# A change to a kernel

A Trainium2 kernel in raw Bass. Each change is traced through the code before it is run; then its result is given, and at the end why.

## The inputs

From the reference program:

~~~python
D_MODEL = 1024
BATCH = 1
SEQ = 2048
DEPTH = 1
DEC_BATCH = 1
DEC_SEQ = 1024
PAST_LEN = 128
MIX_WIDTH = D_MODEL
A_HEADS = 4
A_HEAD_DIM = MIX_WIDTH // 8
A_WIDTH = A_HEADS * A_HEAD_DIM
B_GROUPS = 4
B_GROUP_DIM = MIX_WIDTH // 8
B_WIDTH = B_GROUPS * B_GROUP_DIM
POOL_WINDOWS = (2, 4, 8, 16)
D_FF = ((8 * D_MODEL // 3 + 255) // 256) * 256
EPS = 1e-6
kernel_name = 'hybrid_fourier_pool_encoder'
_drawn_inputs = setup_inputs
def setup_inputs(seed: int = 0) -> dict:
    key = jax.random.key(seed)
    ks = jax.random.split(key, 16)
    f32 = jnp.float32
    def nrm(k, shape, fan_in):
        return jax.random.normal(k, shape, f32) * (fan_in ** -0.5)
    return {
        'x_prompt': jax.random.normal(ks[0], (BATCH, SEQ, D_MODEL), f32),
        'x_sample': jax.random.normal(ks[1], (DEC_BATCH, DEC_SEQ, D_MODEL), f32),
        'norm1_g': 1.0 + 0.02 * jax.random.normal(ks[2], (DEPTH, D_MODEL), f32),
        'w_in': nrm(ks[3], (DEPTH, D_MODEL, MIX_WIDTH), D_MODEL),
        'w_fourier': nrm(ks[4], (DEPTH, A_HEADS, A_HEAD_DIM, A_HEAD_DIM), A_HEAD_DIM),
        'w_pool': nrm(ks[5], (DEPTH, B_GROUPS, B_GROUP_DIM, B_GROUP_DIM), B_GROUP_DIM),
        'pool_scale': 1.0 + 0.02 * jax.random.normal(ks[6], (DEPTH, B_WIDTH), f32),
        'w_out': nrm(ks[7], (DEPTH, MIX_WIDTH, D_MODEL), MIX_WIDTH),
        'norm2_g': 1.0 + 0.02 * jax.random.normal(ks[8], (DEPTH, D_MODEL), f32),
        'w_gate': nrm(ks[9], (DEPTH, D_MODEL, D_FF), D_MODEL),
        'w_up': nrm(ks[10], (DEPTH, D_MODEL, D_FF), D_MODEL),
        'w_down': nrm(ks[11], (DEPTH, D_FF, D_MODEL), D_FF),
        'normf_g': 1.0 + 0.02 * jax.random.normal(ks[12], (D_MODEL,), f32),
    }
def setup_inputs(seed=0):
    import zlib
    import numpy as np
    out = dict(_drawn_inputs(seed))
    spreads = {}
    factors = {'norm1_g': 4.09, 'pool_scale': 5.19, 'norm2_g': 13.121, 'normf_g': 8.335}
    for name, (base, spread) in spreads.items():
        noise = np.random.default_rng([zlib.crc32(name.encode()), seed]).standard_normal(out[name].shape)
        drawn = base * np.exp(spread * noise) if base else spread * noise
        out[name] = __import__('jax').numpy.asarray(drawn.astype(out[name].dtype))
    for name, factor in factors.items():
        out[name] = (out[name] * factor).astype(out[name].dtype)
    return out
~~~

## The kernel

This version passes the check below. Parts that the changes do not touch are left out, as marked.

~~~python
from contextlib import ExitStack
import numpy as np
import concourse.bass as bass
from concourse import mybir
F32 = mybir.dt.float32
F32R = mybir.dt.float32r
ALU = mybir.AluOpType
ACT = mybir.ActivationFunctionType
P = 128
D = 1024
KT = D // P
SEQS = (2048, 1024)
TOKENS = sum(SEQS)
HALF = 512
EPS = 1e-6
HEADS = 4
# ... lines 17 to 21 left out
DMA = 16
# ... lines 23 to 38 left out
def fourier_tables():
    places, width = table_places()
    table = np.zeros((P, width))
    def put(key, rows_by_cols):
        rows, cols = rows_by_cols.shape
        for t in range(rows // P):
            table[:, places[key] + t * cols:places[key] + (t + 1) * cols] = rows_by_cols[t * P:(t + 1) * P]
# ... lines 46 to 55 left out
    channel = np.concatenate([np.cos(angle), np.sin(angle)], axis=1) / np.sqrt(P)
    return table.astype(np.float32), channel.astype(np.float32)
# ... lines 58 to 66 left out
    lo = ctx.enter_context(nc.sbuf_tensor(f"{name}_lo", shape, F32R))
    return lo, nc.alloc_sbuf_tensor_at(f"{name}_raw", shape, F32, offset=at)
class Ahead:
    def __init__(self, nc, ctx):
# ... lines 71 to 85 stand in the diff
        self.tab_loaded = sem("tab_loaded")
        self.z_loaded = sem("zh_loaded0")
        self.w_out_loaded = [sem(f"wout_loaded{i}") for i in range(KT)]
        self.y_loaded = sem("y_loaded")
        at = nc.sbuf_usable_end // 32 * 32
        self.end = at
        at -= 4 * 4 * D
        self.z_out = sb("z_out", [P, 4, HALF], F32, self.end - 4 * 4 * HALF)
        self.zy1 = sb("zy1", [P, HEADS * SEQS[1]], F32, at)
        self.x1 = sb("x1", [P, 4, D], F32, at)
# ... lines 96 to 98 left out
        at = self.end - 2 * 4 * 4 * D
        self.h_out = sb("h_out", [P, 4, KT, P], F32, at)
        self.acc = sb("acc", [P, 8, D], F32, at)
        self.z_stored = [sem(f"z_stored{i}") for i in range(4)]
        self.y_stored = [sem(f"y_stored{i}") for i in range(2)]
        self.yb_stored = [sem(f"yb_stored{i}") for i in range(4)]
        self.x1_stored = [sem(f"x1_stored{i}") for i in range(4)]
        self.h_stored = [sem(f"h_stored{i}") for i in range(4)]
        sizes = {"h": 4 * KT * HALF, "w": 4 * D, "gain": 4 * KT}
# ... lines 108 to 113 left out
        for i in range(3):
            at -= sizes["w"]
            self.w_raw.append(sb(f"w_raw{i}", [P, D], F32, at))
# ... lines 117 to 120 left out
    def reserve_top(self, ctx, stage, size):
        ctx.enter_context(self.nc.sbuf_tensor(f"ahead_top_{stage}", [P, size // 4], F32, side="right"))
        assert self.nc.sbuf_top <= self.end - size
    def reserve(self, ctx, stage, above_tables):
        at = -(-self.nc.sbuf_base // 32) * 32
        assert at == self.bottom
        ctx.enter_context(self.nc.sbuf_tensor(f"ahead_{stage}", [P, (self.tables_bytes + above_tables) // 4], F32))
def three_products(pe, out, w_hi, w_lo, m_hi, m_lo, first, last):
    pe.matmul(out, w_hi, m_hi, start=first, stop=False)
    pe.matmul(out, w_hi, m_lo, start=False, stop=False)
    return pe.matmul(out, w_lo, m_hi, start=False, stop=last)
def refined_rstd(dve, chain, done, std, var, tmp, rstd):
    dve.reciprocal(tmp, std).then_inc(chain, 1)
    dve.wait_ge(chain, done + 1)
    dve.scalar_tensor_tensor(out=rstd, in0=tmp, scalar=-0.5, in1=tmp, op0=ALU.mult, op1=ALU.mult).then_inc(chain, 1)
    dve.wait_ge(chain, done + 2)
    dve.tensor_tensor(rstd, rstd, var, ALU.mult).then_inc(chain, 1)
# ... lines 138 to 144 stand in the diff
        ahead.reserve_top(ctx, "project_in", 4 * 4 * HALF)
        def sb(name, shape, dt=F32):
            return ctx.enter_context(nc.sbuf_tensor(name, shape, dt))
        def sem(name):
            return ctx.enter_context(nc.semaphore(name))
        w_hi = sb("win_hi", [P, KT, D], F32R)
        w_lo, w_raw = low_over_raw(nc, ctx, "win", [P, KT, D])
        xin = sb("xin", [P, 2, 4, D])
# ... lines 153 to 159 stand in the diff
        var = sb("var1", [P, 2, 4])
        std = sb("std1", [P, 2, 4])
        tmp = sb("tmp1", [P, 2, 4])
        rstd = sb("rstd1", [P, 2, 4])
        z_ps = [ctx.enter_context(nc.psum_tensor(f"z_ps{i}", [P, HALF], F32)) for i in range(4)]
        t_ps = [ctx.enter_context(nc.psum_tensor(f"t_ps{i}", [P, HALF], F32)) for i in range(4)]
# ... lines 166 to 170 left out
        w_ready = sem("win_ready")
# ... lines 172 to 175 left out
        xn_ready = sem("xn_ready1")
# ... lines 177 to 180 left out
        z_staged = sem("z_staged")
        z_stored = ahead.z_stored
        block = ctx.enter_context(nc.Block())
        @block.sync
        def _(sp):
# ... lines 186 to 191 stand in the diff
            sp.dma_start(gain[:, :], g1).then_inc(const_loaded, DMA)
# ... lines 193 to 207 stand in the diff
                first = isinstance(j, int) and j == 0
                if not first:
                    act.wait_ge(x_loaded[slot], n * DMA)
                for t in range(4):
# ... lines 212 to 215 left out
                    act.activation(junk[:, :], xin[:, slot, t, :], ACT.Square,
# ... lines 217 to 223 left out
            def stage_z(j, c, first=False):
                act.wait_ge(z_ready, j * KT + c + 1)
                if not (first and c < 4):
                    act.wait_ge(z_stored[c % 4], (j * 2 + c // 4) * DMA)
                act.activation(z_out[:, c % 4, :], z_ps[c % 4][:, :], ACT.Copy).then_inc(z_staged, 1)
            def step(j, n_next, slot, first=False):
                squares(j + 1, n_next, 1 - slot)
                before = 5 if first else 3
                for c in range(before):
                    stage_z(j, c, first)
                for k in range(max(KT - before, 4)):
                    for d in range(2 * k, min(2 * k + 2, KT)):
                        round_h(j + 1, 1 - slot, d)
                    if before + k < KT:
                        stage_z(j, before + k, first)
            squares(0, 0, 0)
            for d in range(KT):
                act.wait_ge(w_loaded[d], DMA)
                act.activation(w_hi[:, d, :], w_raw[:, d, :], ACT.Copy).then_inc(w_hi_done, 1)
# ... lines 243 to 252 left out
        def _(dve):
            def norm(j, slot):
                dve.wait_ge(squares_done, j * 4 + 4)
                dve.tensor_scalar(var[:, slot, :], sumsq[:, slot, :], 1.0 / D, EPS, ALU.mult, ALU.add).then_inc(var_ready, 1)
                dve.wait_ge(std_ready, j + 1)
                refined_rstd(dve, rstd_chain, j * 4, std[:, slot, :], var[:, slot, :], tmp[:, slot, :], rstd[:, slot, :])
                for t in range(4):
                    dve.tensor_scalar(xin[:, slot, t, :], xin[:, slot, t, :], rstd[:, slot, t:t + 1], None,
                                      ALU.mult).then_inc(xn_ready, 1)
            def rest_of_h(j, slot, d):
                dve.wait_ge(h_hi_done, j * KT + d + 1)
                dve.scalar_tensor_tensor(out=h_lo[:, slot, d, :], in0=t_ps[d % 4][:, :], scalar=gain[:, d:d + 1],
                                         in1=h_hi[:, slot, d, :].bitcast(F32), op0=ALU.mult,
                                         op1=ALU.subtract).then_inc(h_ready, 1)
            def step(j, slot):
                norm(j + 1, 1 - slot)
                for d in range(KT):
                    rest_of_h(j + 1, 1 - slot, d)
            norm(0, 0)
            dve.wait_ge(const_loaded, 2 * DMA)
            for d in range(KT):
                dve.wait_ge(w_hi_done, d + 1)
                dve.tensor_tensor(w_lo[:, d, :], w_raw[:, d, :], w_hi[:, d, :].bitcast(F32),
                                  ALU.subtract).then_inc(w_ready, 1)
                rest_of_h(0, 0, d)
            step(0, 0)
            with dve.Fori(0, (NJ - 2) // 2) as it:
                step(it * 2 + 1, 1)
                step(it * 2 + 2, 0)
        @block.tensor
        def _(pe):
            def transposes(j, slot, d, first=False):
                if d == 0:
                    pe.wait_ge(xn_ready, j * 4 + 4)
                if not (first and d < 4):
                    pe.wait_ge(h_ready, j * KT + d - 3)
                for t in range(4):
                    mm = pe.transpose(t_ps[d % 4][:, t * P:(t + 1) * P], xin[:, slot, t, d * P:(d + 1) * P], eye[:, :])
                mm.then_inc(transposed, 1)
            def product(slot, c, d):
                return three_products(pe, z_ps[c % 4][:, :], w_hi[:, d, c * P:(c + 1) * P], w_lo[:, d, c * P:(c + 1) * P],
                                      h_hi[:, slot, d, :], h_lo[:, slot, d, :], d == 0, d == KT - 1)
            def products(j, slot, c):
                pe.wait_ge(z_staged, j * KT + c - 3)
                for d in range(KT):
                    if c == 0:
                        pe.wait_ge(h_ready, j * KT + d + 1)
                    mm = product(slot, c, d)
                mm.then_inc(z_ready, 1)
            def step(j, slot, begin=0):
                before = 4 if begin else 2
                for c in range(begin, max(KT, before + 4)):
                    if c < KT:
                        products(j, slot, c)
                    if 0 <= c - before < 4:
                        transposes(j + 1, 1 - slot, 2 * (c - before))
                        transposes(j + 1, 1 - slot, 2 * (c - before) + 1)
# ... lines 310 to 312 left out
            for d in range(KT):
# ... lines 314 to 316 left out
                pe.wait_ge(w_ready, d + 1)
                for c in range(4):
                    mm = product(0, c, d)
                    if d == KT - 1:
                        mm.then_inc(z_ready, 1)
            step(0, 0, begin=4)
            with pe.Fori(0, (NJ - 2) // 2) as it:
                step(it * 2 + 1, 1)
# ... lines 325 to 337 stand in the diff
    NCOL = 4
    def plan(S):
        lv = levels(S)
# ... lines 341 to 358 left out
        for i, (f, part) in enumerate(tiles):
            M = next((M for M in lv if fold_at[M, part] <= f < fold_at[M, part] + M // 4 // P), BASE)
# ... lines 361 to 374 left out
    ch0 = [0, HEADS * len(plans[0]["groups"])]
    fold0 = [0, HEADS * plans[0]["folds"]]
    chain0 = [0, HEADS * plans[0]["chain"]]
    stage0 = [CREDIT, CREDIT + HEADS * plans[0]["stages"]]
    tok0 = [0, SEQS[0]]
    chunk0 = [0, HEADS * SEQS[0] // HALF]
# ... lines 381 to 384 left out
    BEGIN = 2
    PER_HEAD = len(chunks) // (2 * HEADS - BEGIN)
    def chunks_of(q, h):
        n = (q * HEADS + h - BEGIN) * PER_HEAD
        return range(n, n + PER_HEAD) if n >= 0 else range(0)
    RAW = TW // 4
    with ExitStack() as ctx:
        def sb(name, shape, dt=F32):
            return ctx.enter_context(nc.sbuf_tensor(name, shape, dt))
        def sem(name):
            return ctx.enter_context(nc.semaphore(name))
        ahead.reserve(ctx, "mix", 4 * HEADS * SMAX)
        ahead.reserve_top(ctx, "mix", ahead.yb_bytes)
        tab_lo, tab_raw, tab_loaded = ahead.tab_lo, ahead.tab_raw, ahead.tab_loaded
        tab_hi = sb("tab_hi", [P, TW], F32R)
        zys = [ahead.zy, ahead.zy1]
        folds = sb("folds", [P, NF, P])
        scratch = sb("scratch", [P, SMAX - BASE + SMAX // 2 + 1])
        sums, diff = scratch[:, :SMAX - BASE], scratch[:, SMAX - BASE:]
# ... lines 404 to 411 stand in the diff
        edges = sb("edges", [P, sum(WINDOWS) + 4])
        zb = sb("zb", [P, 4, PAD + SMAX + PAD])
        win = [sb(f"win{i}", [P, PAD + SMAX + PAD]) for i in range(2)]
        yb = ahead.yb
        ch_ps = [ctx.enter_context(nc.psum_tensor(f"ch_ps{i}", [P, NCOL, P], F32)) for i in range(2)]
        cos_ps = [ctx.enter_context(nc.psum_tensor(f"cos_ps{i}", [P, SMAX // 4], F32)) for i in range(2)]
# ... lines 418 to 424 stand in the diff
        chan_w_ps_ready = sem("chan_w_ps_ready")
        chan_w_ready = sem("chan_w_ready")
        z_loaded = [ahead.z_loaded] + [sem(f"zh_loaded{i}") for i in range(1, 2 * HEADS)]
# ... lines 428 to 440 left out
        yb_ready = sem("yb_ready")
        yb_staged = sem("yb_staged")
        yb_stored = ahead.yb_stored
# ... lines 444 to 459 stand in the diff
            load_head(0, 2)
            load_head(0, 3)
            for g in (2, 0, 1):
                load_group(0, g)
            for s in range(4):
                sp.wait_ge(ahead.z_stored[s], 2 * TOKENS // HALF * DMA)
            for h in range(HEADS):
                load_head(1, h)
            for q, S in enumerate(SEQS):
                for h in range(HEADS):
                    for n in chunks_of(q, h):
                        of, g, c = chunks[n]
# ... lines 472 to 477 stand in the diff
                            for i in range(4):
                                sp.wait_ge(yb_stored[i], chunk0[1] // 4 * DMA)
                            sp.dma_start(ahead.y_raw[:, :, :], y_scr[:, :, 0:HALF].rearrange("c p s -> p c s")).then_inc(ahead.y_loaded, DMA)
                    sp.wait_ge(stage_done, (h + 1) * plans[q]["stages"] + stage0[q])
# ... lines 482 to 489 stand in the diff
            def chain(ins):
                nonlocal chained
                chained += 1
                ins.then_inc(pool_chain, 1)
                pool.wait_ge(pool_chain, chained)
            def group(q, g):
                S, k, e = SEQS[q], WINDOWS[g], edge_at[g]
                pool.wait_ge(zb_loaded[g], (q + 1) * DMA)
                if q or g != ORDER[0]:
                    pool.wait_ge(d_by_pool, 4 * q + ORDER.index(g))
                src, lo, hi = zb[:, g, :], PAD - k // 2 + 1, PAD + S + k // 2 - 1
                chain(pool.tensor_tensor(win[0][:, lo:hi], src[:, lo - 1:hi - 1], src[:, lo:hi], ALU.add))
                n, a = 2, 0
                while n < k:
                    lo, hi = lo + n // 2, hi - n // 2
                    chain(pool.tensor_tensor(win[1 - a][:, lo:hi], win[a][:, lo - n // 2:hi - n // 2],
                                             win[a][:, lo + n // 2:hi + n // 2], ALU.add))
                    n, a = 2 * n, 1 - a
                s = win[a][:, PAD:PAD + S]
                z = src[:, PAD:PAD + S]
                inverse = edges[:, inverse_at + g:inverse_at + g + 1].to_broadcast([P, S - k])
                pool.tensor_tensor(s[:, k // 2:S - k // 2], s[:, k // 2:S - k // 2], inverse, ALU.mult)
                pool.tensor_tensor(s[:, :k // 2], s[:, :k // 2], edges[:, e:e + k // 2], ALU.mult)
                chain(pool.tensor_tensor(s[:, S - k // 2:], s[:, S - k // 2:], edges[:, e + k // 2:e + k], ALU.mult))
                pool.tensor_tensor(z, s, z, ALU.subtract).then_inc(d_by_pool, 1)
            pool.memset(diff[:, SMAX // 2:], 0.0).then_inc(zeroed, 1)
            for g in range(4):
                pool.memset(zb[:, g, 0:PAD], 0.0).then_inc(zeroed, 1)
                pool.memset(zb[:, g, PAD + SEQS[0]:PAD + SEQS[0] + PAD], 0.0).then_inc(zeroed, 1)
            pool.wait_ge(zeroed, 9)
            pool.wait_ge(pool_w_loaded, 3 * DMA)
            for g in ORDER:
                group(0, g)
            for i, g in enumerate(ORDER):
                pool.wait_ge(yb_ready, (i + 1) * (SEQS[0] // HALF))
                pool.memset(zb[:, g, PAD + SEQS[1]:PAD + SEQS[1] + PAD], 0.0).then_inc(zeroed, 1)
                pool.wait_ge(zeroed, 9 + i + 1)
                group(1, g)
        @block.scalar
        def _(act):
            act.wait_ge(tab_loaded, DMA)
            for n in range(4):
                act.activation(tab_hi[:, n * RAW:(n + 1) * RAW], tab_raw[:, n * RAW:(n + 1) * RAW], ACT.Copy).then_inc(tab_hi_done, 1)
# ... lines 533 to 584 left out
        def _(dve):
# ... lines 586 to 639 left out
            def outputs(q, h, level):
                S, L, M = SEQS[q], len(plans[q]["levels"]), plans[q]["levels"][level]
                m, step = M // 4, S // M
                y = zys[q][:, bass.ds(h * S, S)]
                dve.wait_ge(sine_copied, h * L + (q * HEADS * len(plans[0]["levels"]) + level + 1))
# ... lines 645 to 685 left out
            for h in range(HEADS):
                dve.wait_ge(z_loaded[HEADS + h], DMA)
# ... lines 688 to 694 left out
        def _(pe):
            pe.wait_ge(chan_loaded, 2 * DMA)
            for part in range(2):
                for h in range(HEADS):
                    mm = pe.matmul(ch_ps[part][:, h, :], chan[:, part, :], wf[:, h, :], start=True, stop=True)
            mm.then_inc(chan_w_ps_ready, 1)
# ... lines 701 to 703 left out
            def channel_products(q, h, g, first=False):
# ... lines 705 to 711 left out
                for i, t in enumerate(p["groups"][g]):
                    f, part = p["tiles"][t]
                    mm = pe.matmul(ch_ps[g % 2][:, i, :], folds[:, f, :], chan_w_of(h, part), start=True, stop=True)
                mm.then_inc(ch_ready, 1)
            def transform(p, out, M, part, width, rows, first, last):
                for r in range(rows):
                    t = p["tile_at"][M, part] + r
                    a = places[M, part] + r * width
                    mm = three_products(pe, out, uv_hi[:, t, :], uv_lo[:, t, :], tab_hi[:, a:a + width], tab_lo[:, a:a + width],
                                        first and r == 0, last and r == rows - 1)
                return mm
            def level_products(q, h, level):
                p = plans[q]
                M = p["levels"][level]
# ... lines 726 to 779 left out
def project_out(nc, ahead, y_scr, x, ident, w_gate, w_up, g2, x1_scr, h2_scr):
    NT = TOKENS // P
    with ExitStack() as ctx:
        def sb(name, shape, dt=F32):
            return ctx.enter_context(nc.sbuf_tensor(name, shape, dt))
        def sem(name):
            return ctx.enter_context(nc.semaphore(name))
        ahead.reserve(ctx, "project_out", 4 * KT * D)
        ahead.reserve_top(ctx, "project_out", ahead.top_bytes)
        w_hi = sb("wout_hi", [P, KT, D], F32R)
        w_lo, w_raw, y_raw = ahead.w_out_lo, ahead.w_out_raw, ahead.y_raw
        y_hi = sb("y_hi", [P, 4, KT, P], F32R)
        y_lo = sb("y_lo", [P, 4, KT, P], F32R)
        x1, h_out = ahead.x1, ahead.h_out
        xn = sb("xn", [P, 2, D])
        junk = sb("junk3", [P, D])
# ... lines 796 to 801 left out
        o_ps = [ctx.enter_context(nc.psum_tensor(f"o_ps{i}", [P, HALF], F32)) for i in range(4)]
        t_ps = [ctx.enter_context(nc.psum_tensor(f"t3_ps{i}", [P, 4, P], F32)) for i in range(4)]
        const_loaded = sem("const_loaded3")
        w_loaded, y_loaded = ahead.w_out_loaded, ahead.y_loaded
        w_hi_done = sem("wout_hi_done")
        w_ready = sem("wout_ready")
        x_loaded = [sem(f"x3_loaded{i}") for i in range(4)]
        y_hi_done = sem("y_hi_done")
        y_ready = sem("y_ready")
        o_ready_half = sem("o_ready_half")
# ... lines 812 to 816 left out
        xn_ready = sem("xn_ready3")
        transposed = sem("transposed3")
        h_staged = sem("h_staged3")
        x1_stored, h_stored = ahead.x1_stored, ahead.h_stored
        block = ctx.enter_context(nc.Block())
        @block.sync
        def _(sp):
            def load_y(j):
# ... lines 825 to 848 stand in the diff
                act.wait_ge(y_loaded, (j + 1) * DMA)
                if not first:
                    act.wait_ge(o_ready_half, j * 8 + 2 * (t - 3))
                act.activation(y_hi[:, t, :, :], y_raw[:, :, t * P:(t + 1) * P], ACT.Copy).then_inc(y_hi_done, 1)
            def norm(n, t):
                act.wait_ge(x1_ready, n * 2 + 2)
                act.activation(junk[:, :], x1[:, t, :], ACT.Square, accum_out=sumsq[:, t:t + 1]).then_inc(squares_done, 1)
                act.wait_ge(var_ready, n + 1)
                act.activation(std[:, t:t + 1], var[:, t:t + 1], ACT.Sqrt).then_inc(std_ready, 1)
            def stage_h(m, slot, stored=None):
                for k in range(2):
                    act.wait_ge(transposed, m * 2 + (k + 1))
                    if k == 0 and stored is not None:
                        act.wait_ge(h_stored[slot], stored)
                    act.activation(h_out[:, slot, 4 * k:4 * k + 4, :], t_ps[(slot % 2) * 2 + k][:, :, :], ACT.Copy).then_inc(h_staged, 1)
            def step(j, t, lead=True, first=False):
                n = j * 4 + t
                if lead:
                    round_y(j + (t + 2) // 4, (t + 2) % 4, first=first and t < 2)
                if not (first and t == 0):
                    norm(n - 1, (t + 3) % 4)
                    uses = j if t else j - 1
                    stage_h(n - 1, (t + 3) % 4, None if isinstance(uses, int) and uses < 1 else uses * DMA)
            for d in range(KT):
# ... lines 873 to 875 left out
                act.activation(w_hi[:, d, :], w_raw[:, d, :], ACT.Copy).then_inc(w_hi_done, 1)
            round_y(0, 1, first=True)
            for s in range(4):
                act.wait_ge(ahead.yb_stored[s], HEADS * TOKENS // HALF // 4 * DMA)
# ... lines 880 to 891 left out
        def _(dve):
            def rest_of_y(j, t):
                dve.wait_ge(y_hi_done, j * 4 + (t + 1))
                dve.tensor_tensor(y_lo[:, t, :, :], y_raw[:, :, t * P:(t + 1) * P], y_hi[:, t, :, :].bitcast(F32),
                                  ALU.subtract).then_inc(y_ready, 1)
            def residual(m, slot, loads):
                dve.wait_ge(x_loaded[slot], loads)
                for c in range(2):
                    dve.wait_ge(o_ready_half, m * 2 + (c + 1))
                    dve.tensor_tensor(x1[:, slot, c * HALF:(c + 1) * HALF], o_ps[(slot % 2) * 2 + c][:, :],
                                      x1[:, slot, c * HALF:(c + 1) * HALF], ALU.add).then_inc(x1_ready, 1)
                dve.wait_ge(squares_done, m + 1)
                one = slice(slot, slot + 1)
                dve.tensor_scalar(var[:, one], sumsq[:, one], 1.0 / D, EPS, ALU.mult, ALU.add).then_inc(var_ready, 1)
                dve.wait_ge(std_ready, m + 1)
                refined_rstd(dve, rstd_chain, m * 4, std[:, one], var[:, one], tmp[:, one], rstd[:, one])
                dve.tensor_scalar(xn[:, slot % 2, :], x1[:, slot, :], rstd[:, one], None, ALU.mult).then_inc(xn_ready, 1)
            def step(j, t, lead=True, first=False):
                if lead:
                    rest_of_y(j + (t + 2) // 4, (t + 2) % 4)
                if not (first and t == 0):
                    residual(j * 4 + (t - 1), (t + 3) % 4, (j + 1) * DMA if t else j * DMA)
            rest_of_y(0, 0)
            for d in range(KT):
                dve.wait_ge(w_hi_done, d + 1)
                dve.tensor_tensor(w_lo[:, d, :], w_raw[:, d, :], w_hi[:, d, :].bitcast(F32),
                                  ALU.subtract).then_inc(w_ready, 1)
            rest_of_y(0, 1)
            for t in range(4):
                step(0, t, first=True)
            with dve.Fori(1, NT // 4 - 1) as j:
                for t in range(4):
                    step(j, t)
            for t in range(4):
                step(NT // 4 - 1, t, lead=t < 2)
# ... lines 927 to 943 stand in the diff
                for k in range(2):
                    if not first:
                        pe.wait_ge(h_staged, m * 2 + (k - 3))
                    for i in range(4):
                        d = 4 * k + i
                        mm = pe.transpose(t_ps[(slot % 2) * 2 + k][:, i, :], xn[:, slot % 2, d * P:(d + 1) * P], eye[:, :])
                    mm.then_inc(transposed, 1)
            def step(j, t, first=False):
                products(j * 4 + t, t, first)
                if not (first and t == 0):
                    transposes(j * 4 + (t - 1), (t + 3) % 4, first=first and t < 3)
            pe.wait_ge(const_loaded, DMA)
            for t in range(4):
                step(0, t, first=True)
            with pe.Fori(1, NT // 4) as j:
# ... lines 959 to 981 stand in the diff
    NP = FT // 2
    ST = HALF // P
    with ExitStack() as ctx:
        def sb(name, shape, dt=F32):
            return ctx.enter_context(nc.sbuf_tensor(name, shape, dt))
        def sem(name):
            return ctx.enter_context(nc.semaphore(name))
# ... lines 989 to 993 left out
        w_hi = sb("w_hi4", [P, 6, D], F32R)
        w_lo = sb("w_lo4", [P, 6, D], F32R)
# ... lines 996 to 999 left out
        junk = sb("junk4", [P, D])
        gain2 = ahead.gain2
        gain_f = sb("gain_f", [P, D])
# ... lines 1003 to 1009 left out
        down_ps = [ctx.enter_context(nc.psum_tensor(f"down_ps{i}", [P, HALF], F32)) for i in range(4)]
# ... lines 1011 to 1013 left out
        w_ready = sem("w_ready4")
# ... lines 1015 to 1032 left out
        block = ctx.enter_context(nc.Block())
# ... lines 1034 to 1047 left out
        def _(sp):
            def load_weights(q, i, ks):
                for k in ks:
                    sp.wait_ge(w_ready, q * 6 + (k - 2))
# ... lines 1052 to 1060 left out
            def load_h(b, half):
                if not fixed(b, 0):
                    sp.wait_ge(up_ready, b * (4 * NP) + (2 * half - 2))
                sp.dma_start(h_raw[half][:, :, :],
                             h2_scr[:, :, bass.ds(b * TB + half * HALF, HALF)].rearrange("d p s -> p d s")).then_inc(h_loaded[half], DMA)
            def load_x1(b, half):
                if not fixed(b, 0):
                    sp.wait_ge(out_stored[half], b * (ST * DMA))
                sp.dma_start(acc[:, half * ST:(half + 1) * ST, :],
                             x1_scr[bass.ds(b * TB + half * HALF, HALF), :].rearrange("(t p) n -> p t n", p=P)).then_inc(x1_loaded[half], DMA)
# ... lines 1071 to 1086 left out
            for t in range(4):
                sp.wait_ge(ahead.x1_stored[t], TOKENS // P // 4 * DMA)
                sp.wait_ge(ahead.h_stored[t], TOKENS // P // 4 * DMA)
            run(sp, body, lambda: None)
        @block.scalar
        def _(act):
            def round_w(q, ks):
                for k in ks:
# ... lines 1095 to 1101 left out
                    act.activation(w_hi[:, k % 6, :], raw[k % 3][:, :], ACT.Copy).then_inc(w_hi_done, 1)
# ... lines 1103 to 1160 left out
        def _(dve):
            def rest_of_w(q, ks):
                for k in ks:
                    dve.wait_ge(w_hi_done, q * 6 + (k + 1))
                    dve.tensor_tensor(w_lo[:, k % 6, :], raw[k % 3][:, :], w_hi[:, k % 6, :].bitcast(F32),
                                      ALU.subtract).then_inc(w_ready, 1)
# ... lines 1167 to 1172 left out
            def product(q, m):
                dve.wait_ge(silu_done, q * 4 + (m + 1))
                dve.wait_ge(up_ready, q * 4 + (m + 1))
                dve.tensor_tensor(prod[:, m % 2, :], up_ps[m % 2][:, :], silu[:, m % 2, :], ALU.mult).then_inc(prod_done, 1)
                dve.wait_ge(a_hi_done, q * 4 + (m + 1))
                dve.tensor_tensor(a_lo[:, m, :], prod[:, m % 2, :], a_hi[:, m, :].bitcast(F32),
                                  ALU.subtract).then_inc(a_ready, 1)
# ... lines 1180 to 1188 left out
            def last_norm_var(b, half):
# ... lines 1190 to 1192 left out
                dve.tensor_scalar(var[:, these], sumsq[:, these], 1.0 / D, EPS, ALU.mult, ALU.add).then_inc(var_ready, 1)
# ... lines 1194 to 1235 left out
        def _(pe):
            def up(q, m, b, first):
# ... lines 1238 to 1240 left out
                for part, ps in ((0, gate_ps), (1, up_ps)):
                    k = 2 * tile + part
                    if half == 0:
                        pe.wait_ge(w_ready, q * 6 + (k + 1))
                    for d in range(KT):
                        if first and tile == 0 and part == 0:
                            pe.wait_ge(h_ready, b * (2 * KT) + (half * KT + d + 1))
                        mm = three_products(pe, ps[m % 2][:, :], w_hi[:, k, d * P:(d + 1) * P], w_lo[:, k, d * P:(d + 1) * P],
                                            h_hi[:, half, d, :], h_lo[half][:, d, :], d == 0, d == KT - 1)
                    mm.then_inc((gate_ready, up_ready)[part], 1)
            def down(q, half):
                pe.wait_ge(a_ready, q * 4 + (2 * half + 2))
                if half == 0:
                    pe.wait_ge(w_ready, q * 6 + 6)
                for t in range(ST):
                    for c in range(2):
# ... lines 1257 to 1259 left out
                        for f in range(2):
                            m = 2 * half + f
                            mm = three_products(pe, down_ps[g % 4][:, :], a_hi[:, m, t * P:(t + 1) * P], a_lo[:, m, t * P:(t + 1) * P],
                                                w_hi[:, 4 + f, c * HALF:(c + 1) * HALF], w_lo[:, 4 + f, c * HALF:(c + 1) * HALF],
                                                f == 0, f == 1)
                        mm.then_inc(down_ready, 1)
# ... lines 1266 to 1275 left out
        @block.gpsimd
        def _(pool):
            def store(b, half):
                for t in range(ST):
                    pool.wait_ge(out_ready, b * (2 * ST) + (half * ST + t + 1))
                    pool.dma_start(out[bass.ds(b * TB + (half * ST + t) * P, P), :],
                                   acc[:, half * ST + t, :]).then_inc(out_stored[half], DMA)
            with pool.Fori(0, NB) as b:
                for half in range(2):
                    store(b, half)
            for half in range(2):
                pool.wait_ge(out_stored[half], NB * ST * DMA)
def encoder(nc, x, w_in, w_fourier, w_pool, w_out, w_gate, w_up, w_down, g1, g2, gf, pool_gain,
            table, channel, edge, ident, out):
    def scratch(name, shape):
        return nc.dram_tensor(name, shape, F32, kind="Internal").ap()
    z_scr = scratch("z_scr", (KT, P, TOKENS))
    y_scr = scratch("y_scr", (KT, P, TOKENS))
    x1_scr = scratch("x1_scr", (TOKENS, D))
# ... lines 1295 to 1302 stand in the diff
    import concourse.bacc as bacc
    from concourse.bass_utils import run_bass_kernel_spmd
    def a(v):
        return np.ascontiguousarray(np.asarray(v))
# ... lines 1307 to 1310 left out
    table, channel = fourier_tables()
    arrays = {
        "x": a(np.concatenate([a(x_prompt)[0], a(x_sample)[0]], axis=0)),
        "w_in": a(w_in)[0],
        "w_fourier": a(w_fourier)[0],
        "w_pool": a(w_pool)[0],
        "w_out": a(w_out)[0],
# ... lines 1318 to 1320 left out
        "g1": by_partition(a(norm1_g)[0]),
        "g2": by_partition(a(norm2_g)[0]),
        "gf": a(normf_g),
        "pool_gain": by_partition(a(pool_scale)[0]),
        "table": table,
        "channel": channel,
        "edge": edge_counts(),
        "ident": np.eye(P, dtype=np.float32),
# ... lines 1329 to 1332 left out
    out = nc.dram_tensor("out", (TOKENS, D), F32, kind="ExternalOutput").ap()
# ... lines 1334 to 1337 left out
~~~

## The check

Each version is built for the chip and then run in the instruction-level simulator with its race detector on. The run must end, and the outputs must be finite and agree with the reference within bounds. A version can fail by a data race, a semaphore race, a deadlock, NaN or inf, wrong values, a read of memory that it has not written, or a refusal by the build. The simulator fills memory that was never written with NaN and refuses most reads of bytes that still belong to an earlier tile.

## Change 1, to the kernel above

~~~diff
--- before.py
+++ after.py
@@ -71,15 +71,19 @@
         self.nc = nc
         self.bottom = -(-nc.sbuf_base // 32) * 32
         TW = table_places()[1]
-        above = self.bottom + 4 * TW
+        tables = self.bottom + 4 * (2 + HEADS) * P
+        above = tables + 4 * TW
+        self.tables_bytes = above - self.bottom
         def sb(name, shape, dt, offset):
             return nc.alloc_sbuf_tensor_at(name, shape, dt, offset=offset)
         def sem(name):
             return ctx.enter_context(nc.semaphore(name))
-        self.tables_bytes = 4 * TW
-        self.tab_lo = sb("tab_lo", [P, TW], F32R, self.bottom)
-        self.tab_raw = sb("tab_raw", [P, TW], F32, self.bottom)
-        self.y_raw = sb("y_raw", [P, KT, HALF], F32, self.bottom)
+        self.chan = sb("chan", [P, 2, P], F32, self.bottom)
+        self.wf = sb("wf", [P, HEADS, P], F32, self.bottom + 4 * 2 * P)
+        self.chan_loaded = sem("chan_loaded")
+        self.tab_lo = sb("tab_lo", [P, TW], F32R, tables)
+        self.tab_raw = sb("tab_raw", [P, TW], F32, tables)
+        self.y_raw = sb("y_raw", [P, KT, HALF], F32, tables)
         self.zy = sb("zy", [P, HEADS * SEQS[0]], F32, above)
         self.w_out_lo = sb("wout_lo", [P, KT, D], F32R, above)
         self.w_out_raw = sb("wout_raw", [P, KT, D], F32, above)
@@ -138,7 +142,7 @@
     dve.wait_ge(chain, done + 3)
     dve.scalar_tensor_tensor(out=rstd, in0=rstd, scalar=1.5, in1=tmp, op0=ALU.add, op1=ALU.mult).then_inc(chain, 1)
     dve.wait_ge(chain, done + 4)
-def project_in(nc, ahead, x, w_in, g1, ident, z_scr, table):
+def project_in(nc, ahead, x, w_in, g1, ident, z_scr, table, channel, w_fourier):
     NJ = TOKENS // HALF
     with ExitStack() as ctx:
         ahead.reserve(ctx, "project_in", 4 * SEQS[0])
@@ -153,7 +157,7 @@
         h_hi = sb("h_hi", [P, 2, KT, HALF], F32R)
         h_lo = sb("h_lo", [P, 2, KT, HALF], F32R)
         z_out = ahead.z_out
-        junk = sb("junk1", [P, D])
+        junk = sb("junk1", [P, D], mybir.dt.bfloat16)
         eye = sb("eye1", [P, P])
         gain = sb("gain1", [P, KT])
         sumsq = sb("sumsq1", [P, 2, 4])
@@ -186,6 +190,9 @@
             def load_x(j, slot):
                 sp.dma_start(xin[:, slot, :, :],
                              x[bass.ds(j * HALF, HALF), :].rearrange("(t p) d -> p t d", p=P)).then_inc(x_loaded[slot], DMA)
+            def store_z(j, c):
+                sp.wait_ge(z_staged, j * KT + c + 1)
+                sp.dma_start(z_scr[c, :, bass.ds(j * HALF, HALF)], z_out[:, c % 4, :]).then_inc(z_stored[c % 4], DMA)
             for t in range(4):
                 sp.dma_start(xin[:, 0, t, :], x[t * P:(t + 1) * P, :]).then_inc(x_first[t], DMA)
             sp.dma_start(eye[:, :], ident).then_inc(const_loaded, DMA)
@@ -193,15 +200,21 @@
             for d in range(KT):
                 sp.dma_start(w_raw[:, d, :], w_in[d * P:(d + 1) * P, :]).then_inc(w_loaded[d], DMA)
             load_x(1, 1)
-            with sp.Fori(0, (NJ - 2) // 2) as it:
+            with sp.Fori(0, NJ // 2 - 1) as it:
                 for slot in range(2):
-                    j = it * 2 + 2 + slot
-                    sp.wait_ge(transposed, (j - 1) * KT)
-                    load_x(j, slot)
+                    sp.wait_ge(transposed, (it * 2 + slot + 1) * KT)
+                    load_x(it * 2 + slot + 2, slot)
+                    for c in range(KT):
+                        store_z(it * 2 + slot, c)
+            sp.dma_start(ahead.chan[:, :, :], channel.rearrange("p (a c) -> p a c", a=2)).then_inc(ahead.chan_loaded, DMA)
+            sp.dma_start(ahead.wf[:, :, :], w_fourier.rearrange("h c d -> c h d")).then_inc(ahead.chan_loaded, DMA)
             sp.dma_start(ahead.tab_raw[:, :], table).then_inc(ahead.tab_loaded, DMA)
             for s in range(4):
                 sp.wait_ge(z_stored[s], 2 * (SEQS[0] // HALF) * DMA)
             sp.dma_start(ahead.zy[:, 0:SEQS[0]], z_scr[0, :, 0:SEQS[0]]).then_inc(ahead.z_loaded, DMA)
+            for j in range(NJ - 2, NJ):
+                for c in range(KT):
+                    store_z(j, c)
         @block.scalar
         def _(act):
             def squares(j, n, slot):
@@ -325,13 +338,7 @@
                 step(it * 2 + 2, 0)
             for c in range(KT):
                 products(NJ - 1, (NJ - 1) % 2, c)
-        @block.gpsimd
-        def _(pool):
-            with pool.Fori(0, NJ) as j:
-                for c in range(KT):
-                    pool.wait_ge(z_staged, j * KT + c + 1)
-                    pool.dma_start(z_scr[c, :, bass.ds(j * HALF, HALF)], z_out[:, c % 4, :]).then_inc(z_stored[c % 4], DMA)
-def mix(nc, ahead, w_out, z_scr, y_scr, channel, w_fourier, w_pool, pool_gain, edge):
+def mix(nc, ahead, w_out, z_scr, y_scr, w_pool, pool_gain, edge):
     places, TW = table_places()
     top = levels(max(SEQS))
     SMAX = max(SEQS)
@@ -404,8 +411,7 @@
         uv_hi = sb("uv_hi", [P, UV, P], F32R)
         uv_lo = sb("uv_lo", [P, UV, P], F32R)
         sine_part = sb("sine_part", [P, 2, SMAX // 4])
-        chan = sb("chan", [P, 2, P])
-        wf = sb("wf", [P, HEADS, P])
+        chan, wf, chan_loaded = ahead.chan, ahead.wf, ahead.chan_loaded
         chan_w = sb("chan_w", [P, 2, HEADS, P])
         wp = sb("wp", [P, 4, P])
         pg = sb("pg", [P, 4])
@@ -418,7 +424,6 @@
         sin_ps = [ctx.enter_context(nc.psum_tensor(f"sin_ps{i}", [P, SMAX // 4], F32)) for i in range(2)]
         base_ps = [sin_ps[len(p["levels"]) % 2][:, 0:BASE] for p in plans]
         yb_ps = [ctx.enter_context(nc.psum_tensor(f"yb_ps{i}", [P, HALF], F32)) for i in range(2)]
-        chan_loaded = sem("chan_loaded")
         pool_w_loaded = sem("pool_w_loaded")
         tab_hi_done = sem("tab_hi_done")
         tab_ready = sem("tab_ready")
@@ -444,16 +449,14 @@
         block = ctx.enter_context(nc.Block())
         @block.sync
         def _(sp):
-            sp.dma_start(chan[:, :, :], channel.rearrange("p (a c) -> p a c", a=2)).then_inc(chan_loaded, DMA)
-            sp.dma_start(wf[:, :, :], w_fourier.rearrange("h c d -> c h d")).then_inc(chan_loaded, DMA)
             def load_head(q, h):
                 S = SEQS[q]
                 sp.dma_start(zys[q][:, h * S:(h + 1) * S], z_scr[h, :, tok0[q]:tok0[q] + S]).then_inc(z_loaded[q * HEADS + h], DMA)
             def load_group(q, g):
                 S = SEQS[q]
                 sp.dma_start(zb[:, g, PAD:PAD + S], z_scr[HEADS + g, :, tok0[q]:tok0[q] + S]).then_inc(zb_loaded[g], DMA)
+            load_group(0, 3)
             load_head(0, 1)
-            load_group(0, 3)
             sp.dma_start(wp[:, :, :], w_pool.rearrange("g c d -> c g d")).then_inc(pool_w_loaded, DMA)
             sp.dma_start(pg[:, :], pool_gain).then_inc(pool_w_loaded, DMA)
             sp.dma_start(edges[:, :], edge).then_inc(pool_w_loaded, DMA)
@@ -472,6 +475,9 @@
                         at = tok0[of] + c * HALF
                         sp.wait_ge(yb_staged, n + 1)
                         sp.dma_start(y_scr[HEADS + g, :, at:at + HALF], yb[:, n % 4, :]).then_inc(yb_stored[n % 4], DMA)
+                        d = n - (HEADS - BEGIN) * PER_HEAD
+                        if 0 <= d < KT:
+                            sp.dma_start(ahead.w_out_raw[:, d, :], w_out[d * P:(d + 1) * P, :]).then_inc(ahead.w_out_loaded[d], DMA)
                         if of == 0 and c == SEQS[0] // HALF - 1:
                             load_group(1, g)
                         if n == chunk0[1] - 1:
@@ -482,8 +488,6 @@
                     sp.dma_start(y_scr[h, :, tok0[q]:tok0[q] + S], zys[q][:, h * S:(h + 1) * S]).then_inc(y_stored[q], DMA)
                 if q == 0:
                     sp.wait_ge(y_stored[0], HEADS * DMA)
-                    for d in range(KT):
-                        sp.dma_start(ahead.w_out_raw[:, d, :], w_out[d * P:(d + 1) * P, :]).then_inc(ahead.w_out_loaded[d], DMA)
         @block.gpsimd
         def _(pool):
             chained = 0
@@ -825,24 +829,45 @@
                 sp.dma_start(y_raw[:, :, :], y_scr[:, :, bass.ds(j * HALF, HALF)].rearrange("c p s -> p c s")).then_inc(y_loaded, DMA)
             def load_x(j, t):
                 sp.dma_start(x1[:, t, :], x[bass.ds(j * HALF + t * P, P), :]).then_inc(x_loaded[t], DMA)
+            def store_x1(j, t):
+                sp.wait_ge(xn_ready, j * 4 + (t + 1))
+                sp.dma_start(x1_scr[bass.ds(j * HALF + t * P, P), :], x1[:, t, :]).then_inc(x1_stored[t], DMA)
+            def store_h(m, slot):
+                sp.wait_ge(h_staged, m * 2 + 2)
+                sp.dma_start(h2_scr[:, :, bass.ds(m * P, P)].rearrange("d p s -> p d s"), h_out[:, slot, :, :]).then_inc(h_stored[slot], DMA)
             sp.dma_start(eye[:, :], ident).then_inc(const_loaded, DMA)
             sp.wait_ge(ahead.y_stored[1], HEADS * DMA)
             for t in range(4):
                 load_x(0, t)
             for s in range(4):
                 sp.wait_ge(ahead.yb_stored[s], HEADS * TOKENS // HALF // 4 * DMA)
-            with sp.Fori(1, NT // 4) as j:
-                sp.wait_ge(y_ready, j * 4)
-                load_y(j)
+            def step(j, t, more):
+                if more and t == 1:
+                    sp.wait_ge(y_ready, (j + 1) * 4)
+                    load_y(j + 1)
+                store_x1(j, t)
+                if t or not (isinstance(j, int) and j == 0):
+                    store_h(j * 4 + (t - 1), (t + 3) % 4)
+                if more and t:
+                    sp.wait_ge(x1_stored[t - 1], (j + 1) * DMA)
+                    load_x(j + 1, t - 1)
+                if more and t == 3:
+                    sp.wait_ge(x1_stored[3], (j + 1) * DMA)
+                    load_x(j + 1, 3)
+            for t in range(4):
+                step(0, t, True)
+            with sp.Fori(1, NT // 4 - 1) as j:
                 for t in range(4):
-                    sp.wait_ge(x1_stored[t], j * DMA)
-                    load_x(j, t)
+                    step(j, t, True)
             sp.dma_start(ahead.gain2[:, :], g2).then_inc(ahead.gain2_loaded, DMA)
             for i, w in enumerate((w_gate, w_up, w_gate)):
                 sp.dma_start(ahead.w_raw[i][:, :], w[i // 2]).then_inc(ahead.w_loaded[i], DMA)
             for t in range(4):
                 sp.wait_ge(h_stored[t], DMA)
             sp.dma_start(ahead.h2_raw[:, :, :], h2_scr[:, :, 0:HALF].rearrange("d p s -> p d s")).then_inc(ahead.h2_loaded, DMA)
+            for t in range(4):
+                step(NT // 4 - 1, t, False)
+            store_h(NT - 1, 3)
         @block.scalar
         def _(act):
             def round_y(j, t, first=False):
@@ -927,17 +952,25 @@
             residual(NT - 1, 3, NT // 4 * DMA)
         @block.tensor
         def _(pe):
+            def product(t, c, d):
+                return three_products(pe, o_ps[(t % 2) * 2 + c][:, :], y_hi[:, t, d, :], y_lo[:, t, d, :],
+                                      w_hi[:, d, c * HALF:(c + 1) * HALF], w_lo[:, d, c * HALF:(c + 1) * HALF],
+                                      d == 0, d == KT - 1)
             def products(n, t, first=False):
                 pe.wait_ge(y_ready, n + 1)
+                if first and t == 0:
+                    for d in range(KT):
+                        pe.wait_ge(w_ready, d + 1)
+                        for c in range(2):
+                            mm = product(t, c, d)
+                            if d == KT - 1:
+                                mm.then_inc(o_ready_half, 1)
+                    return
                 for c in range(2):
                     if not (first and t < 2):
                         pe.wait_ge(x1_ready, n * 2 + (c - 3))
                     for d in range(KT):
-                        if first and t == 0 and c == 0:
-                            pe.wait_ge(w_ready, d + 1)
-                        mm = three_products(pe, o_ps[(t % 2) * 2 + c][:, :], y_hi[:, t, d, :], y_lo[:, t, d, :],
-                                            w_hi[:, d, c * HALF:(c + 1) * HALF], w_lo[:, d, c * HALF:(c + 1) * HALF],
-                                            d == 0, d == KT - 1)
+                        mm = product(t, c, d)
                     mm.then_inc(o_ready_half, 1)
             def transposes(m, slot, first=False):
                 pe.wait_ge(xn_ready, m + 1)
@@ -959,23 +992,6 @@
                 for t in range(4):
                     step(j, t)
             transposes(NT - 1, 3)
-        @block.gpsimd
-        def _(pool):
-            def store_x1(j, t):
-                pool.wait_ge(xn_ready, j * 4 + (t + 1))
-                pool.dma_start(x1_scr[bass.ds(j * HALF + t * P, P), :], x1[:, t, :]).then_inc(x1_stored[t], DMA)
-            def store_h(m, slot):
-                pool.wait_ge(h_staged, m * 2 + 2)
-                pool.dma_start(h2_scr[:, :, bass.ds(m * P, P)].rearrange("d p s -> p d s"), h_out[:, slot, :, :]).then_inc(h_stored[slot], DMA)
-            for t in range(4):
-                store_x1(0, t)
-                if t:
-                    store_h(t - 1, t - 1)
-            with pool.Fori(1, NT // 4) as j:
-                for t in range(4):
-                    store_x1(j, t)
-                    store_h(j * 4 + (t - 1), (t + 3) % 4)
-            store_h(NT - 1, 3)
 def ffn(nc, ahead, x1_scr, h2_scr, w_gate, w_up, w_down, gf, out):
     TB = 2 * HALF
     NB = TOKENS // TB
@@ -1295,8 +1311,8 @@
     h2_scr = scratch("h2_scr", (KT, P, TOKENS))
     with ExitStack() as ctx:
         ahead = Ahead(nc, ctx)
-        project_in(nc, ahead, x, w_in, g1, ident, z_scr, table)
-        mix(nc, ahead, w_out, z_scr, y_scr, channel, w_fourier, w_pool, pool_gain, edge)
+        project_in(nc, ahead, x, w_in, g1, ident, z_scr, table, channel, w_fourier)
+        mix(nc, ahead, w_out, z_scr, y_scr, w_pool, pool_gain, edge)
         project_out(nc, ahead, y_scr, x, ident, w_gate, w_up, g2, x1_scr, h2_scr)
         ffn(nc, ahead, x1_scr, h2_scr, w_gate, w_up, w_down, gf, out)
 def kernel(x_prompt, x_sample, norm1_g, w_in, w_fourier, w_pool, pool_scale, w_out, norm2_g, w_gate, w_up, w_down, normf_g):
~~~

### Trace

1. Hunks in order.
- `Ahead`: `chan`, `wf` and `chan_loaded` placed at `bottom`; tables, `y_raw`, `zy` and `w_out_*` shift up 3072 bytes; `tables_bytes` grows by 3072.
- `project_in`: new parameters, `junk1` becomes bf16, z stores move from gpsimd to sync, and `chan`/`wf` loads are added there.
- `mix`: parameters, buffers and semaphore dropped; `load_group(0, 3)` put before `load_head(0, 1)`; the `w_out` loads move into the chunk loop.
- `project_out`: `store_x1`/`store_h` move to sync with a new `step`; PE's first `products` goes d-outer; gpsimd block removed.
- `encoder`: call arguments follow.

2. Space. `chan` takes 4·2·128 = 1024 bytes and `wf` 4·4·128 = 2048, and 4·(2+4)·128 = 3072 is the shift, so the tables begin exactly after `wf`. In `mix` the same 3072 bytes leave the ordinary allocations. In `project_in` the reserve grows by 3072 and `junk1` shrinks from 4096 to 2048, so the net is +1024. The known parts there: five 32768-byte tensors are 163840, `junk1` 2048, `eye1` 512, gain and statistics 192, reserve 3072+8192 plus 4·TW, top 8192. That is 186048 + 4·TW. Against about 208 KiB, 4·TW may reach about 26,800. TW comes from left-out lines, so the total cannot be formed. In `project_out` the reserve grows by 3072; its total also depends on TW. A small residual risk remains.

3. Operand legality of bf16 `junk1`. ACT writes it to SBUF, and nothing printed reads it. The sum goes to `sumsq`, an F32 tile by the default of `sb`. The Trainium skill's page on ScalarE activation tables says the accumulator adds the fp32 results along the free dim, so narrowing the elementwise output leaves the sum alone.

4. `project_in` on sync, NJ = 6, `Fori(0, 2)`.
- it=0, slot 0: wait `transposed` ≥ 8, load block 2, `store_z(0, 0..7)` waiting `z_staged` 1..8.
- it=0, slot 1: wait 16, load block 3 into slot 1, store block 1.
- it=1: wait 24, load 4, store 2; wait 32, load 5, store 3.

The old waits for j = 2..5 were 8, 16, 24, 32, so these agree.

5. Can the shared queue form a cycle there? ACT `stage_z(0, 4)` needs `z_stored[0]` ≥ 16, from `store_z(0, 0)`, which follows only `transposed` ≥ 8 (block 0, transposed before its products end). Sync then waits for 16, block 1's transposes, interleaved in PE `step(0)`; these need `h_ready` and block 1's x, loaded before the loop. All of block 0's z stores precede that wait, so ACT can run on to `round_h(1, ·)`. Block 3's load follows block 0's stores and is first needed by ACT's `squares(3)` in step 2. A middle trip: sync waits 24 after storing block 1; block 2's transposes sit in PE step 1, whose products wait on `z_staged`, which needs block 0's stores, already released. The last load, block 5, waits 32 (PE step 2) and is needed in step 4. No cycle.

6. After the loop. Sync loads `chan`, `wf`, table, then waits `z_stored[s]` ≥ 2·4·16 = 128. Blocks 0..3 give two stores per slot each, 8·16 = 128, all already issued ahead. Then the `zy` load, then stores of blocks 4 and 5. `stage_z(4, 0)` waits 128, satisfied; `stage_z(4, 4)` waits 144, given by `store_z(4, 0)`. `mix` waits 2·6·16 = 192 before loading `zy1` over `z_out`: `sp.wait_ge(ahead.z_stored[s], 2 * TOKENS // HALF * DMA)` closes that reuse. The reordered `load_group(0, 3)` reads tokens 0..2047 only, complete at 128; the stores in flight write from 2048 on.

7. `chan`/`wf` bytes. Who writes before PE reads? The two sync loads, 16 each on `chan_loaded`; PE has `pe.wait_ge(chan_loaded, 2 * DMA)`, the full sum, so neither can be partial. The bytes are inside each reserve from `bottom`, and `project_in` has no other tenant there. `y_raw`, `tab_lo` and `tab_raw` move together, so their mutual overlay is unchanged.

8. `w_out` loads in `mix`. `w_out_raw` lies on `zy` (both at `above`, 32768 bytes), so an early load would destroy head data. Chunks are 24, PER_HEAD = 24 // 6 = 4. d = n − 2·4, so d = 0 is n = 8. `chunks_of(0, 2)` is 0..3, `(0, 3)` is 4..7, `(1, 0)` is 8..11, `(1, 1)` is 12..15. Loads d = 0..7 therefore fall in q = 1, heads 0 and 1. Before q = 1 the kept line `sp.wait_ge(y_stored[0], HEADS * DMA)` has passed, so every `zy` store has landed. Each d is issued once, one semaphore each. Sequence 1 works in `zy1`. The overlay is safe.

9. `project_out` sync, first trips.
- (0,0): `store_x1` waits `xn_ready` 1.
- (0,1): wait `y_ready` 4, `load_y(1)`, `store_x1` waits 2, `store_h(0, 0)` waits `h_staged` 2, wait `x1_stored[0]` 16, `load_x(1, 0)`.
- (0,2): `xn_ready` 3, `h_staged` 4, `load_x(1, 1)`.
- (0,3): `xn_ready` 4, `h_staged` 6, load slots 2 and 3.

Does `load_y(1)` come in time? DVE `step(0, 1)` does `rest_of_y(0, 3)` (`y_ready` 4) and residual 0 (`xn_ready` 1). Only `step(0, 2)` waits for `y_hi` of block 1, whose ACT rounding needs `y_loaded` 32. By then sync is free to issue it.

10. Further trips. `store_x1(0, 3)` needs residual 3 in DVE `step(1, 0)`, which needs `rest_of_y(1, 2)`, from the loaded y block 1, and x loads of 16 only. Residual 4 in `step(1, 1)` needs `load_x(1, 0)`, issued earlier. At j=1, t=0 sync waits `xn_ready` 5 and `h_staged` 8 (ACT step(1,0), requiring `h_stored[3]` ≥ 0). At t=1, `y_ready` 8 comes from DVE `step(1, 1)`, and `load_y(2)` precedes its use in `step(1, 2)`. ACT's `stage_h(7, 3)` wants 16, from `store_h(3, 3)`. `Fori(1, 5)` loads through block 5.

11. Tail. Prefetches for `ffn`, then `h_stored[t]` ≥ 16 (stores 0..3, long issued), then step 5 without loads: `store_h(19..22)`, and `store_h(23, 3)`. Six stores per slot give 96, which `ffn` waits for on both families. No x1 overwrite precedes `x1_stored`, and `xn_ready` comes after ACT's square.

12. PE `products` at (0,0): two groups interleave in `o_ps[0]` and `o_ps[1]`. Each is 2 KiB per partition, one whole bank, so one group's start flag does not reach the other's bits. Within a bank d runs 0..7 with start at 0 and stop at 7; increments are c=0, then c=1, as DVE's `m * 2 + (c + 1)` expects. Transposes wait unchanged.

13. Weighing. No certain fault emerged. The riskiest access is the `w_out_raw` load over `zy`, closed by the `y_stored[0]` wait; next is sync carrying both loads and stores, traced free of cycles. The unformed `project_in` total leaves a build refusal as the main alternative. The forecast is a pass.

Verdict before the run: it passes the check (chance of passing: 88 in 100).

### Result

The version passed the check.

## Why change 1 passed

A near version deadlocked:

~~~text
DeadlockException: Deadlock detected!
simulate(): machine quiescent with 22 timeline(s) still parked — deadlock:
  Core 0: DVE waits for ACT, ACT waits for SP, SP waits for DVE.
  The program has branches, so an instruction said to be still to come may never run.
  Core 0: DVE is stuck at I-3945 (TensorTensor, kernel.py:920): y_hi_done (Sem198) is 4 and must be >= 5. ACT I-3670 (Activation, kernel.py
~~~

From that version to this one:

~~~diff
--- before.py
+++ after.py
@@ -843,10 +843,10 @@
                 sp.wait_ge(ahead.yb_stored[s], HEADS * TOKENS // HALF // 4 * DMA)
             def step(j, t, more):
+                if more and t == 1:
+                    sp.wait_ge(y_ready, (j + 1) * 4)
+                    load_y(j + 1)
                 store_x1(j, t)
                 if t or not (isinstance(j, int) and j == 0):
                     store_h(j * 4 + (t - 1), (t + 3) % 4)
-                if more and t == 1:
-                    sp.wait_ge(y_ready, (j + 1) * 4)
-                    load_y(j + 1)
                 if more and t:
                     sp.wait_ge(x1_stored[t - 1], (j + 1) * DMA)
~~~

It holds because sync now carries both loads and stores in `project_out`, and `step` issues `load_y(j + 1)` ahead of `store_x1(j, t)` at t == 1. Its guard, `sp.wait_ge(y_ready, (j + 1) * 4)`, needs at j = 0 only `y_ready` 4, from `rest_of_y(0, 3)` in DVE's `step(0, 1)`. The earlier `store_x1(0, 0)` needs only `xn_ready` 1, from residual 0 in that same step.

The near version has these three lines after the stores. There `store_x1(0, 1)` waits for `xn_ready` 2, that is residual 1 in DVE's `step(0, 2)`. That step first runs `rest_of_y(1, 0)`, which waits for `y_hi_done` 5. ACT's `round_y(1, 0)` waits for `y_loaded` 2·16 = 32, and only `load_y(1)`, queued behind the store on sync, raises it.

The message shows this ring: DVE waits for ACT, ACT for SP, SP for DVE, with `y_hi_done` at 4 and 5 required. It names the DVE wait; the exact SP wait, likely `store_x1(0, 1)`, is not in the printed part.

The deciding rule, from the code and the message: a semaphore wait on sync holds back every later DMA issue there. The kernel before the change kept the stores on gpsimd, so their `xn_ready` and `h_staged` waits were not queued ahead of `load_y` on sync.

On a chip. No chip run of this version is shown, and a pass in the simulator leaves that open.

The trace in hindsight. The forecast was right. Step 9 decided it: it set `load_y(1)` against `rest_of_y(1, 0)` and found the load needs `y_ready` 4 and `y_loaded` 32 is wanted only in `step(0, 2)`. Step 10 carried the order to j = 1, where `y_ready` 8 comes from DVE's `step(1, 1)`.



Step 13 ranked the `w_out_raw` load over `zy` above this order, while the near run shows the sync order to be the place that breaks. Step 2 could not form the total because TW is left out, and step 8's 24 chunks rest on a left-out list. The pass settles the space doubt for the build.

To carry over. When stores move onto a queue that also issues loads, take each store's wait, follow it to the engine step that meets it, and check that every load this step needs first is issued before that wait.
